# A change to a kernel

A Trainium2 kernel in raw Bass. Each change is traced through the code before it is run; then its result is given, and at the end why.

## The inputs

From the reference program:

~~~python
D_MODEL = 1024
BATCH = 1
SEQ = 256
DEPTH = 1
HEAD_DIM = 64
A_Q_HEADS = 8
A_KV_HEADS = 2
A_WINDOW = 128
B_GROUPS = ((128, 1), (512, 4), (2048, 16))
B_HEADS_PER_GROUP = 8
A_WIDTH = A_Q_HEADS * HEAD_DIM
B_WIDTH = B_HEADS_PER_GROUP * HEAD_DIM
N_BRANCHES = 2
N_BUCKETS = 32
MAX_DISTANCE = 1024
REL_HEADS = A_Q_HEADS + len(B_GROUPS) * B_HEADS_PER_GROUP
PROJ_SIZES = (A_WIDTH, A_KV_HEADS * HEAD_DIM, A_KV_HEADS * HEAD_DIM,
              len(B_GROUPS) * B_WIDTH, len(B_GROUPS) * B_WIDTH, len(B_GROUPS) * B_WIDTH,
              A_WIDTH, B_WIDTH, N_BRANCHES * D_MODEL)
IN_WIDTH = sum(PROJ_SIZES)
EPS = 1e-6
NEG_INF = -1e30
DEPTH_2 = 2
BRANCH_W = D_MODEL // 2
N_BRANCH = 3
NSA_HEADS = 8
NSA_GROUPS = 2
NSA_HPG = NSA_HEADS // NSA_GROUPS
NSA_DH = BRANCH_W // NSA_HEADS
NSA_KV = NSA_GROUPS * NSA_DH
CMP_BLOCK = 32
CMP_STRIDE = 16
CMP_HIDDEN = 2 * NSA_DH
SEL_BLOCK = 64
SEL_TOPK = 8
WINDOW = 512
Q_BLOCK = 128
RET_HEADS = 4
RET_DK = RET_DV // 2
def setup_inputs(seed=0):
    out = dict(first_inputs(seed))
    for name, value in second_inputs(seed + 1).items():
        if name != "x":
            out[name + "_2"] = value
    return out
def setup_inputs(seed=0):
    import zlib
    import numpy as np
    out = dict(_drawn_inputs(seed))
    spreads = {}
    factors = {'norm_gain': 8.0,
     'q_norm_a': 8.0,
     'k_norm_a': 8.0,
     'q_norm_b': 8.0,
     'k_norm_b': 8.0,
     'sink_a': 8.0,
     'b_merge': 8.0,
     'cmp_pe_k_2': 29.328,
     'ret_gn_2': 23.12,
     'conv_b_2': 162.706,
     'conv_ln_b_2': 51.696,
     'rel_table_2': 8.0,
     'norm_mix_2': 8.0,
     'cmp_w1_k_2': 8.0,
     'cmp_w2_k_2': 8.0,
     'cmp_pe_v_2': 8.0,
     'cmp_w1_v_2': 8.0,
     'cmp_w2_v_2': 8.0,
     'conv_w_2': 5.464,
     'conv_ln_g_2': 50.353,
     'norm_mlp_2': 8.0}
    for name, (base, spread) in spreads.items():
        noise = np.random.default_rng([zlib.crc32(name.encode()), seed]).standard_normal(out[name].shape)
        drawn = base * np.exp(spread * noise) if base else spread * noise
        out[name] = jnp.asarray(drawn.astype(out[name].dtype))
    for name, factor in factors.items():
        out[name] = (out[name] * factor).astype(out[name].dtype)
    return out
~~~

## The kernel

This version passes the check below. Parts that the changes do not touch are left out, as marked.

~~~python
from contextlib import ExitStack
import numpy as np
import concourse.bass as bass
from concourse import mybir
F32 = mybir.dt.float32
F32R = mybir.dt.float32r
ALU = mybir.AluOpType
ACT = mybir.ActivationFunctionType
AX = mybir.AxisListType
P = 128
TOKENS, D = 256, 1024
NB = TOKENS // P
KC = D // P
HD = 64
H = 8
HALF = 4 * 512
PAIRS = [0, 4, 1, 5, 2, 6, 3, 7]
SLOTS = 6
HI_SLOTS = 3
# ... lines 20 to 27 left out
TOEP = 3 * P
RUN = 2 * P
A_ROW, B_ROW = 2 * 3 * RUN, 2 * 5 * RUN
ROW = A_ROW + B_ROW + 512
# ... lines 32 to 41 left out
NORMED = ["qa", "kava", "qb0", "qb1", "qb2", "kb0", "kb1", "kb2"]
# ... lines 43 to 45 left out
FIRST_WIDE = ["ga", "gb", "mg0", "mg1", "mg2", "mg3"]
# ... lines 47 to 59 left out
FIRST_HALVES = halves_of(FIRST_PANELS, ())
# ... lines 61 to 63 left out
def transposed(name):
    return [f"{name}{b}" for b in range(NB)]
def by_columns(name):
    return [f"{name}{b}{i}" for i in range(2) for b in range(NB)]
def units_first():
    return [("A", h, 1) for h in PAIRS] + [("B", h, 2) for h in range(H)]
# ... lines 70 to 85 left out
def make_plan(panels, steps, slots, extra):
    steps = list(steps)
    plan = {}
    for p in panels:
        for s in range(KC):
            at = []
            if s in slots and steps:
                step = steps.pop(0)
                if step:
                    at.append(step)
            plan[p, s] = at + [(e, 0) for e in extra.get((p, s), [])]
    assert not steps
    return plan
FIRST_PLAN = make_plan(FIRST_WIDE, pair_steps(units_first(), 0), range(KC), {("mg2", 3): ["yA"]})
# ... lines 100 to 107 left out
def plan_tiles(plan, units):
    out = []
    for steps in plan.values():
        for e, u, *g in steps:
            if e == "S":
                out += [score_tile(units[2 * u + i], g[0]) for i in range(2)]
            elif e == "T":
                out += [f"T{units[u][0]}{units[u][1]}{g}" for g in range(units[u][2])]
            elif e in ("R0", "R2"):
                out += [e, f"R{int(e[1]) + 1}"]
            elif e in ("rot", "oR", "cv", "cz", "y", "yA"):
                out += transposed(e)
# ... lines 120 to 128 stand in the diff
def last_half(name, p, halves):
    i = [h for h, _ in halves].index(name)
    return p.startswith("cmpH") or all(q != p for _, q in halves[i + 1:])
def used_before(name, halves):
    i = [h for h, _ in halves].index(name)
# ... lines 134 to 136 left out
class Turns:
    def __init__(self, names, buffers, before=None):
        self.before = before or [0] * buffers
        self.at, count = {}, list(self.before)
        start = sum(self.before)
        for i, n in enumerate(names):
            b = (start + i) % buffers
            self.at[n] = (b, count[b])
            count[b] += 1
        self.after = count
        self.each = [c - b for c, b in zip(count, self.before)]
class Part:
    def __init__(self, tiles, panels, halves, high, names, l):
        self.turns = dict(tile=tiles, panel=panels, half=halves, high=high)
        self.halves = names
        self.l = l
    def turn(self, kind, name):
        t = self.turns[kind]
        b, before = t.at[name]
        return b, before if self.l is None else self.l * t.each[b] + before
# ... lines 157 to 166 left out
def area_map(sizes):
    at, end = {}, 0
    for name, size in sizes:
        at[name] = (end, end + size)
        end += size
    return at, end
AREA_1, END_1 = area_map([
# ... lines 174 to 178 left out
BUCKETS = 32
# ... lines 180 to 184 left out
def within(name, skip, size):
    at = AREA_2[name][0] + skip
# ... lines 187 to 198 left out
LOW_OF_BRANCH = (AREA_2["yc"], AREA_2["brT_lo"], within("L", 0, 1024))
# ... lines 200 to 204 left out
AREA = max(END_1, END_2)
def block_kernel(nc, a, out):
    ctx = ExitStack()
    with ctx:
        def sb(name, *shape):
            return ctx.enter_context(nc.sbuf_tensor(name, [P, *shape], F32))
        def sem(name):
            return ctx.enter_context(nc.semaphore(name))
# ... lines 213 to 216 left out
        ring, ring_lo = both_types("ring", SLOTS + HI_SLOTS, HALF)
        hT_hi = ctx.enter_context(nc.sbuf_tensor("hT_high", [P, KC, TOKENS], F32R))
        hT_lo = ctx.enter_context(nc.sbuf_tensor("hT_low", [P, KC, TOKENS], F32R))
# ... lines 220 to 229 left out
        area, area_r = both_types("area", AREA)
# ... lines 231 to 237 left out
        def head_bias(kind, head, odd):
            at, n = (0, 3) if kind == "A" else (A_ROW, 5)
# ... lines 240 to 245 left out
        def one(name):
            if name == "sga":
                return decay[:, :, :].rearrange("p h t -> p (h t)")
            s, e = AREA_1[name]
            return area[:, s:e]
# ... lines 251 to 253 left out
        def parts(name, at, n):
            s = name[0] + at
            return area_r[:, s:s + n]
# ... lines 257 to 278 left out
        low = stat[:, 223:224]
        rstd_sq = st(232, 2)
        rstd_half = st(234, 2)
        ident_loaded = sem("identity_loaded")
# ... lines 283 to 291 stand in the diff
        par_loaded = sem("layer_parameters_loaded")
        bmerge_loaded = sem("merge_bias_loaded")
        gain_loaded = sem("norm_gain_loaded")
        x_high = sem("operand_high_part_ready")
        En_loaded = sem("layer_bias_loaded")
        E_loaded = [sem(f"head_bias{i}_loaded") for i in range(2)]
        E_used = sem("head_bias_used")
        half_loaded = [sem(f"half{i}_loaded") for i in range(SLOTS)]
        half_used = sem("half_used")
        high_ready = sem("high_part_ready")
# ... lines 302 to 360 left out
        part_1 = Part(TILES_1, PANELS_1, HALVES_1, HIGH_1, FIRST_HALVES, None)
# ... lines 362 to 380 left out
        def width_of(name):
            return 4 * 280 if name.startswith("vsg") else 4 * 256 if name.startswith("kava") else HALF
        def places(part, n):
            if n < len(part.halves):
                name = part.halves[n][0]
                slot, before = part.turn("half", name)
                return name, slot, before, part.turns["high"].at[name][0]
            name = LAYER_HALVES[n - len(part.halves)][0]
            slot, before = HALVES_2.at[name]
            if part.l is not None:
                before = part.l * HALVES_2.each[slot] + (HALVES_2.each[slot] + before)
            return name, slot, before, HIGH_2.at[name][0]
        def past_end(part, n):
            return part.l == LAYERS - 1 and n >= len(part.halves)
        def round_half(act, part, n):
            if past_end(part, n):
                return
            name, slot, before, hi = places(part, n)
            if n >= HI_SLOTS:
# ... lines 400 to 408 stand in the diff
        def round_after(act, part, *used):
            for half in used:
                round_half(act, part, index_of(part, half) + HI_SLOTS)
        def low_half(g, part, n):
            if past_end(part, n):
                return
# ... lines 415 to 420 stand in the diff
                g.tensor_tensor(ring_lo[:, slot, w // 2:w], ring[:, slot, w // 2:w], ring_lo[:, SLOTS + hi, w // 2:w], ALU.subtract)\
                 .then_inc(low_ready, 1)
                return
            g.wait_ge(high_ready, count(part, len(FIRST_HALVES), N_HALVES, n + 1))
            g.tensor_tensor(ring_lo[:, slot, 0:w], ring[:, slot, 0:w], ring_lo[:, SLOTS + hi, 0:w], ALU.subtract).then_inc(low_ready, 1)
        def next_ready(part, i, b):
            return (0 if part.l is None else 4 * (part.l + 1)) + 2 * i + b + 1
        def sorted_columns(t, i, b):
            return t[:, 4 * i:4 * i + 4, :].rearrange("p k (i b s) -> p k b i s", b=NB, s=2)[:, :, b]
        def first_branch_parts(t):
            if t == 0:
                return (parts(AREA_1["qaT"], 0, 1024).rearrange("p (c t) -> p c t", c=4),
                        decay_r[:, :, :])
            return [parts(AREA_1["qbT"], 1024 * i, 1024).rearrange("p (c t) -> p c t", c=4) for i in range(2)]
        def branch_parts(i):
            return [parts(at, skip, 1024).rearrange("p (c t) -> p c t", c=4)
                    for at, skip in ((AREA_2["brT"], 1024 * i), (LOW_OF_BRANCH[i], 0))]
        def hidden_parts():
            return [parts(AREA_2["ffT"], 8192 * i, 8192).rearrange("p (k t) -> p k t", k=32) for i in range(2)]
# ... lines 440 to 443 left out
        def tile_sem(part, name):
            return tile_evicted[part.turn("tile", name)[0]]
        def panel_sem(part, name):
            return panel_evicted[part.turn("panel", name)[0]]
# ... lines 448 to 458 left out
        def normed_out(v, part, i):
# ... lines 460 to 487 left out
            v.sem_inc(y_ready, 1)
# ... lines 489 to 514 left out
                v.drain()
                for b in range(NB):
                    to = heads_of_group(y[:, b, :], i)
                    e = v.tensor_tensor(to, to, heads_of_group(yc[:, b, :], i), ALU.add)
                e.then_inc(y_ready, 1)
# ... lines 520 to 531 stand in the diff
                if i >= SLOTS:
                    wait_used(sp, part, part.halves[i - SLOTS][0])
                w = width_of(name)
                sp.dma_start(ring[:, slot, 0:w], source[:, 0:w]).then_inc(half_loaded[slot], 16)
            def load_first(i):
                name = FIRST_HALVES[i][0]
                load_half(part_1, name, a["w_first"][i])
# ... lines 539 to 548 stand in the diff
                load_first(i)
            sp.wait_ge(rows_stored, 16 * 3)
            Es = one("E").rearrange("p (s j) -> p s j", s=2)
            def load_bias(n):
                if n >= 2:
                    sp.wait_ge(E_used, n - 1)
                if n < 4:
                    for i in range(2):
                        for odd in range(2):
                            sp.dma_start(Es[odd:P:2, n % 2, i * TOEP:(i + 1) * TOEP], head_bias("A", n + 4 * i, odd))\
                              .then_inc(E_loaded[n % 2], 16)
                else:
                    for odd in range(2):
                        sp.dma_start(Es[odd:P:2, n % 2, 0:5 * P], head_bias("B", n - 4, odd)).then_inc(E_loaded[n % 2], 16)
            names = [h for h, _ in FIRST_HALVES]
# ... lines 564 to 567 left out
            sp.wait_ge(squares, NB)
            wait_done(sp, tile_done, part_1, "tile", "x11")
            sp.dma_start(x[:, :, :], a["x"].rearrange("(b p) d -> p b d", p=P)).then_inc(x_again, 16)
            used_at = {}
            for slot, steps in enumerate(FIRST_PLAN.values()):
# ... lines 573 to 585 left out
            sp.wait_ge(group_done, 4)
            sp.dma_start(two("En").rearrange("p (h j) -> p h j", h=H), toeplitz()).then_inc(En_loaded, 16)
            sp.dma_start(two("gain"), a["gains"][0].partition_broadcast(P)).then_inc(gain_loaded, 16)
            wait_done(sp, panel_done, part_1, "panel", "br01")
            sp.dma_start(decay[:, :, :], a["decay"]).then_inc(decay_loaded, 16)
            for i in range(SLOTS):
                name = LAYER_HALVES[i][0]
                slot = HALVES_2.at[name][0]
                wait_used(sp, part_1, FIRST_HALVES[len(FIRST_HALVES) - SLOTS + i][0])
                sp.dma_start(ring[:, slot, :], a["w_layers"][i]).then_inc(half_loaded[slot], 16)
            for l in range(LAYERS):
                part = layer(l)
                for i, (name, p) in enumerate(LAYER_HALVES):
                    if i >= SLOTS:
                        load_half(part, name, a["w_layers"][l * N_HALVES + i])
                    if name == "down0/6":
                        sp.wait_ge(squared, l * 8 + 8)
                        sp.dma_start(two("gain"), a["gains"][l + 1].partition_broadcast(P)).then_inc(gain_loaded, 16)
# ... lines 604 to 606 left out
                sp.wait_ge(panel_done[b], before + 1)
                sp.dma_start(par[:, :], a["par"][l + 1]).then_inc(par_loaded, 16)
                for i in range(SLOTS):
                    name = LAYER_HALVES[i][0]
                    slot = HALVES_2.at[name][0]
                    wait_used(sp, part, LAYER_HALVES[len(LAYER_HALVES) - SLOTS + i][0])
                    sp.dma_start(ring[:, slot, :], a["w_layers"][l * N_HALVES + (N_HALVES + i)]).then_inc(half_loaded[slot], 16)
            for b in range(NB):
                sp.wait_ge(result_ready, b + 1)
                sp.dma_start(out.rearrange("(b p) d -> b p d", p=P)[b], tok[:, b, :]).then_inc(stored, 16)
            sp.wait_ge(stored, 32)
            sp.wait_ge(par_loaded, 16 * LAYERS)
            for s in range(SLOTS):
                sp.wait_ge(half_loaded[s], 16 * (HALVES_2.after[s] + (LAYERS - 1) * HALVES_2.each[s]))
        @block.tensor
        def _(pe):
# ... lines 623 to 650 left out
            def rows_out(part, name, of, halves, width=512, plan=None, step=None, ready=None, after={}):
                ps, done = panel_for(part, name)
                for i, half in enumerate(halves):
                    if ready:
                        ready(i)
                    hi, lo = (w[:, 0:4 * width].rearrange("p (k n) -> p k n", k=4) for w in wait_parts(part, half))
# ... lines 657 to 672 left out
            def columns_out(part, name):
                ps, done = panel_for(part, name)
                for i in range(2):
                    hi, lo = (w.rearrange("p (k n) -> p k n", k=KC) for w in wait_parts(part, f"{name}/{i}"))
# ... lines 677 to 683 left out
            def columns_out_by_chunks(part, name, before_last, after):
                ps, done = panel_for(part, name)
                for group in range(2):
                    if group:
                        before_last()
                    for i in range(2):
                        hi, lo = (w.rearrange("p (k n) -> p k n", k=KC) for w in wait_parts(part, f"{name}/{i}"))
# ... lines 691 to 700 left out
            def turn(part, name, source, n=4, rows=P):
                ps, done = tile_for(part, name)
                for i in range(n):
                    mm = pe.transpose(ps[0:rows, i * P:(i + 1) * P], source(i), ident[:, :])
                mm.then_inc(done, 1)
            def turn_columns(part, name, rows, i, ready, base):
                pe.wait_ge(ready, base + (i + 1))
                for b in range(NB):
                    turn(part, f"{name}{b}{i}", lambda c: rows[:, b, (4 * i + c) * P:(4 * i + c + 1) * P])
# ... lines 710 to 712 left out
            def project_merged(part, branch, of, last_chunk, base):
                rows_out(part, branch, of, [f"{branch}/0"], after={2: lambda: turn_columns(part, "m", tok, 0, merged, base)})
# ... lines 715 to 717 left out
            def turn_next(part, i, b):
                pe.wait_ge(h_ready, next_ready(part, i, b))
                turn(part, f"n{b}{i}", lambda c: tok[:, b, (4 * i + c) * P:(4 * i + c + 1) * P])
            def turn_next_at(part, i, at):
                return {at + b: lambda b=b: turn_next(part, i, b) for b in range(NB)}
# ... lines 723 to 727 left out
            two_halves = lambda n: [f"{n}/0", f"{n}/1"]
            part = part_1
            onehot = parts(AREA_1["onehot"], 0, ROW)[0:2 * BUCKETS + 1, :].rearrange("p (t j) -> p t j", t=9)
            tabs = parts(AREA_1["tabs_parts"], 0, 40)[0:2 * BUCKETS + 1, :]
# ... lines 732 to 738 stand in the diff
                def product(k, of, w, first=False, last=False):
                    for b in range(NB):
                        mm = pe.matmul(ps[:, b, :], of[:, k, b * P:(b + 1) * P], w[:, k % 4, :], start=first, stop=last)
                    return mm
                for i in range(2):
                    ks = range(4 * i, 4 * i + 4)
                    low, high = (ring_lo[:, s, :].rearrange("p (k n) -> p k n", k=4)
                                 for s in (part.turn("half", f"qa/{i}")[0], SLOTS + part.turn("high", f"qa/{i}")[0]))
                    pe.wait_ge(x_high, 2 * i + NB)
                    if i == 0:
                        pe.wait_ge(first_high, 1)
                    else:
                        pe.wait_ge(high_ready, 2)
                    for k in ks:
# ... lines 753 to 760 stand in the diff
                    if i == 0:
                        pe.wait_ge(first_low, 1)
                    else:
                        pe.wait_ge(low_ready, 2)
                    for k in ks:
                        if k == 2:
                            pe.wait_ge(low_ready, 1)
# ... lines 768 to 776 stand in the diff
                pe.matmul(ps[0:H, :], tabs[:, t * H:(t + 1) * H], onehot[:, i, :], start=True, stop=True).then_inc(done, 1)
            staged = tok[:, :, :].rearrange("p b (s n) -> p b s n", s=2)
            def turn_heads(n):
                p = NORMED[n]
                for b in range(NB):
                    pe.wait_ge(head_normed, NB * n + b + 1)
                    turn(part, f"{p}{b}", lambda c: staged[:, b, n % 2, c * P:(c + 1) * P], n=1 if p == "kava" else 4)
            for n, p in enumerate(FIRST_PANELS[:11]):
                between = {k: lambda i=i: head_bias_row(i) for (q, k), i in BIAS_AT.items() if q == p}
                if p == "qb0":
                    between[5] = lambda: turn_heads(0)
                if p == "qa":
                    first_panel()
                else:
                    rows_out(part, p, of_h, two_halves(p), 256 if p == "kava" else 512, after=between)
                if 2 <= n <= len(NORMED):
                    turn_heads(n - 1)
            qaT, kaT = one("qaT").rearrange("p (c t) -> p c t", c=4), one("kaT")
            qbT = one("qbT").rearrange("p (g c t) -> p g c t", g=3, c=4)
            kbT = one("kbT").rearrange("p (g c t) -> p g c t", g=3, c=4)
            va = one("va").rearrange("p (b n) -> p b n", b=2)
            vb = one("vb").rearrange("p (g b n) -> p g b n", g=3, b=2)
            def head_rows(h):
                s = HD * (h // 4)
                return slice(s, s + HD), h % 4
# ... lines 802 to 824 left out
            def open_group(u, base):
                if u % GROUP == 0 and (base is not None or u):
                    pe.wait_ge(group_evicted, u // GROUP if base is None else base + u // GROUP)
# ... lines 828 to 880 left out
            for l in range(LAYERS):
# ... lines 882 to 903 left out
                def compress(i):
                    name, half = (("cmpHk", "w1k"), ("cmpHv", "w1v"))[i]
# ... lines 906 to 965 left out
                def step_layer(e, u, g=0):
                    kind, h, _ = units[u]
# ... lines 968 to 1053 left out
                def turn_last(b):
                    pe.wait_ge(z_ready, l * NB + b + 1)
                    turn(part, f"z{b}1", lambda c: x[:, b, (4 + c) * P:(5 + c) * P])
# ... lines 1057 to 1066 left out
        def _(act):
            def row_squares(b, n):
                return act.activation(tok[:, b, :], x[:, b, :], ACT.Square, accum_out=ss[:, b:b + 1]).then_inc(squares, 1)
            def evict_next(part, i, b):
                ps = tile_of(act, part, f"n{b}{i}")
                act.activation(hT_hi[:, 4 * i:4 * i + 4, b * P:(b + 1) * P], ps[:, :].rearrange("p (c t) -> p c t", c=4),
                               ACT.Copy).then_inc(x_high, 1)
            def finish_next(part):
                for b in range(NB):
                    act.wait_ge(h_ready, next_ready(part, 1, b))
                    if b:
                        act.wait_ge(squares, 2 + 4 * (0 if part.l is None else part.l + 1) + b)
                    act.activation(two("sq")[:, 0:D], x[:, b, :], ACT.Square, accum_out=ss[:, b:b + 1]).then_inc(squares, 1)
# ... lines 1080 to 1089 stand in the diff
            def evict_x(i, b):
                ps = tile_of(act, part, f"x{b}{i}")
                for c in range(4):
# ... lines 1093 to 1110 stand in the diff
            rows_b = rows[:, A_ROW:A_ROW + B_ROW].rearrange("p (s g j) -> p g s j", s=2, g=5)
            def evict_bias_row(t):
                ps = tile_of(act, part, f"bias{t}")
                if t == 8:
                    to, of = rows[:, A_ROW + B_ROW:ROW], ps[0:H, :]
                else:
                    to = rows_a[:, t] if t < 3 else rows_b[:, t - 3]
                    of = ps[0:H, :].rearrange("p (s j) -> p s j", s=2)
                act.activation(to, of, ACT.Copy).then_inc(tile_sem(part, f"bias{t}"), 1)
            def store_bias_rows():
                for last_tile, s, e in ((2, 0, A_ROW), (7, A_ROW, A_ROW + B_ROW), (8, A_ROW + B_ROW, ROW)):
                    for t in range(last_tile - 2, last_tile + 1):
                        b, before = part.turn("tile", f"bias{t}")
                        act.wait_ge(tile_evicted[b], before + 1)
                    act.dma_start(bias_rows[:, s:e], rows[:, s:e]).then_inc(rows_stored, 16)
            squares_of = one("L").rearrange("p (b n) -> p b n", b=4)
            gain = dict(qa=0, kava=1, qb0=2, qb1=2, qb2=2, kb0=3, kb1=3, kb2=3)
            def evict_heads(n):
                p = NORMED[n]
# ... lines 1130 to 1162 left out
            def step_first(e, u, g=0):
# ... lines 1164 to 1170 left out
                elif e == "T":
                    PT = one("PT").rearrange("p (s g j) -> p s g j", s=2, g=2)[:, u % 2]
                    if u >= 2:
                        wait_products(act, part, u - 2)
                    for g in range(n):
                        ps = tile_of(act, part, f"T{kind}{h}{g}")
                        act.activation(PT[:, g, :], ps[:, :], ACT.Copy).then_inc(tile_sem(part, f"T{kind}{h}{g}"), 1)
                elif e == "V" and u + 2 < len(units):
                    exp_first(u + 2)
            for n, p in enumerate(FIRST_PANELS[:17]):
                for s in range(KC):
                    if s == 4:
                        round_after(act, part, f"{p}/0")
                    elif s == 6 and p == "qb0":
                        evict_heads(0)
                    if (p, s) in BIAS_AT:
                        evict_bias_row(BIAS_AT[p, s])
                    for e in FIRST_PLAN.get((p, s), []):
                        step_first(*e)
# ... lines 1190 to 1197 stand in the diff
                        if n >= 1:
                            act.wait_ge(head_sum, NB * (n - 1) + b + 1)
                        act.activation(squares_of[:, b, 0:w], ps[:, b, 0:w], ACT.Square, scale=rstd[:, b:b + 1]).then_inc(head_sq, 1)
                elif p in ("vb0", "vb1", "vb2"):
                    g = int(p[2])
                    to = one("vb").rearrange("p (g b n) -> p g b n", g=3, b=2)
                    for b in range(NB):
                        act.activation(to[:, g, b, :], ps[:, b, :], ACT.Identity, scale=rstd[:, b:b + 1]).then_inc(panel_sem(part, p), 1)
                elif p in ("ga", "gb"):
                    to = one("mgt").rearrange("p (c b n) -> p c b n", c=4, b=2)[:, :, 1, :]
                    for b in range(NB):
                        act.activation(to[:, b + 2 * (p == "gb"), :], ps[:, b, :], ACT.Tanh, scale=rstd_half[:, b:b + 1]).then_inc(gate_tanh, 1)
                else:
                    c = int(p[2])
                    to = one("mgt").rearrange("p (c b n) -> p c b n", c=4, b=2)
                    src = tok[:, :, :].rearrange("p b (s n) -> p b s n", s=2)
                    if c == 0:
                        bg, before = part.turn("panel", "gb")
                        act.wait_ge(panel_evicted[bg], before * 2 + 2)
                    for b in range(NB):
# ... lines 1218 to 1224 stand in the diff
            def evict_merged(part, i):
                for b in range(NB):
                    ps = tile_of(act, part, f"m{b}{i}")
                    if part.l is None:
                        to, of = sorted_columns(hT_hi, i, b), ps[:, :].rearrange("p (c i s) -> p c i s", c=4, s=2)
                    else:
                        to, of = hT_hi[:, 4 * i:4 * i + 4, b * P:(b + 1) * P], ps[:, :].rearrange("p (c t) -> p c t", c=4)
                    act.activation(to, of, ACT.Copy, scale=0.5).then_inc(merged_high, 1)
            round_after(act, part, "br00/0", "br01/0", "br10/0")
            evict_merged(part, 0)
            round_after(act, part, "br11/0")
            evict_merged(part, 1)
            round_after(act, part, "wo0/0", "wo0/1", "wo1/0")
# ... lines 1238 to 1240 left out
            round_after(act, part, "wo1/1")
            for l in range(LAYERS):
                part = layer(l)
                tz = two("tz").rearrange("p (b n) -> p b n", b=2)
                round_after(act, part, "gr/0")
# ... lines 1246 to 1270 left out
                def step_layer(e, u, g=0):
                    kind, h, _ = units[u]
# ... lines 1273 to 1276 left out
                    elif e == "T":
# ... lines 1278 to 1281 left out
                        act.activation(PT, ps[:, 0:3 * P], ACT.Copy).then_inc(tile_sem(part, f"T{kind}{h}0"), 1)
# ... lines 1283 to 1313 left out
                    elif e == "PcT":
                        ps = tile_of(act, part, "PcT")
                        act.activation(two("PcT"), ps[:, :], ACT.Copy).then_inc(tile_sem(part, "PcT"), 1)
                    elif e == "y":
                        for b in range(NB):
                            ps = tile_of(act, part, f"y{b}")
                            act.activation(branch_parts(0)[0][:, :, b * P:(b + 1) * P], ps[:, :].rearrange("p (c t) -> p c t", c=4),
                                           ACT.Copy, scale=0.5).then_inc(y_high, 1)
# ... lines 1322 to 1370 left out
                for i in range(FF_PANELS):
                    round_after(act, part, f"ff{i}/0")
                    act.wait_ge(squares_full, l * 8 + (i + 1))
                    act.activation(hidden_parts()[0][:, 4 * i:4 * i + 4, :], sq[:, i % 2, :].rearrange("p (k t) -> p k t", k=4),
                                   ACT.Copy).then_inc(squares_high, 1)
# ... lines 1376 to 1388 left out
        def _(v):
            part = part_1
            v.memset(one("tabs")[2 * BUCKETS:2 * BUCKETS + 1, :], 1.0).then_inc(pad_ready, 1)
# ... lines 1392 to 1400 left out
            def bias_table_parts():
                whole, split = one("tabs"), parts(AREA_1["tabs_parts"], 0, 40)
                first_copy, second_copy, mask = slice(0, BUCKETS), slice(BUCKETS, 2 * BUCKETS), slice(2 * BUCKETS, 2 * BUCKETS + 1)
                v.wait_ge(table_loaded, 16 * 4)
                v.tensor_copy(split[first_copy, :], whole[first_copy, :]).then_inc(table_parts, 1)
                v.tensor_copy(split[mask, :], whole[mask, :]).then_inc(table_parts, 1)
                v.tensor_copy(split[second_copy, :], whole[second_copy, :])
                v.drain()
                v.tensor_tensor(split[second_copy, :], whole[second_copy, :], split[second_copy, :], ALU.subtract).then_inc(table_parts, 1)
            lows = [0]
            def lows_to(part, half):
                until = index_of(part, half) + HI_SLOTS + 1
                for n in range(lows[0], until):
                    low_half(v, part, n)
                lows[0] = until
# ... lines 1416 to 1426 left out
            def outputs_low(part, name, to, scale, base):
                for b in range(NB):
                    ps = tile_of(v, part, f"{name}{b}")
                    v.wait_ge(y_high, base + (b + 1))
                    bs = slice(b * P, (b + 1) * P)
                    v.scalar_tensor_tensor(to[1][:, :, bs], ps[:, :].rearrange("p (c t) -> p c t", c=4), scale,
                                           to[0][:, :, bs], ALU.mult, ALU.subtract).then_inc(tile_sem(part, f"{name}{b}"), 1)
            def low_tile(part, name, i, b, scale):
                ps = tile_of(v, part, f"{name}{b}{i}")
                ks, bs = slice(4 * i, 4 * i + 4), slice(b * P, (b + 1) * P)
                if part.l is None:
                    lo, of, hi = sorted_columns(hT_lo, i, b), ps[:, :].rearrange("p (c i s) -> p c i s", c=4, s=2), sorted_columns(hT_hi, i, b)
                else:
                    lo, of, hi = hT_lo[:, ks, bs], ps[:, :].rearrange("p (c t) -> p c t", c=4), hT_hi[:, ks, bs]
                v.scalar_tensor_tensor(lo, of, scale, hi, ALU.mult, ALU.subtract).then_inc(tile_sem(part, f"{name}{b}{i}"), 1)
# ... lines 1442 to 1445 left out
            def first_low_tile(i, b):
                v.wait_ge(x_high, 2 * i + b + 1)
                ps = tile_of(v, part, f"x{b}{i}")
                bs = slice(b * P, (b + 1) * P)
                for c in range(4):
                    k = 4 * i + c
# ... lines 1452 to 1469 stand in the diff
            squares_of = one("L").rearrange("p (b n) -> p b n", b=4)
            staged = tok[:, :, :].rearrange("p b (s n) -> p b s n", s=2)
            units = units_first()
            Es = one("E").rearrange("p (s j) -> p s j", s=2)
            def bias_of(u):
                return u // 2 if u < H else u - 4
            def logits_group(u, g):
                kind, h, n = units[u]
                L = one("L").rearrange("p (s b j) -> p s b j", s=2, b=2)[:, u % 2]
# ... lines 1479 to 1486 left out
                for b in range(NB):
                    init = first[:, 12 + h:13 + h] if kind == "A" else low
                    if g == 0:
                        at = backwards(P * (1 - b), TOKENS, end=TOEP * (1 + (u % 2 if kind == "A" else 0)))
                    else:
                        at = backwards(0, TOKENS, end=5 * P)
# ... lines 1493 to 1503 left out
                if kind == "B" or u % 2 == 1:
                    v.sem_inc(E_used, 1)
# ... lines 1506 to 1514 left out
            for n, p in enumerate(FIRST_PANELS[:17]):
                for s in range(KC):
                    if s == 2 and n >= 1:
                        lows_to(part, f"{FIRST_PANELS[n - 1]}/1")
                    elif s == 6:
# ... lines 1520 to 1525 stand in the diff
                        v.wait_ge(head_sq, NB * n + b + 1)
                        if n >= 1:
# ... lines 1528 to 1535 stand in the diff
                        if n >= 2:
                            tile_of(v, part, f"{NORMED[n - 2]}{b}")
                        e = v.scalar_tensor_tensor(staged[:, b, n % 2, 0:nh * HD].rearrange("p (h d) -> p h d", d=HD),
                                                   ps[:, b, 0:nh * HD].rearrange("p (h d) -> p h d", d=HD), rstd[:, b:b + 1],
                                                   hr[:, b, 0:nh].unsqueeze(2).broadcast_to([P, nh, HD]), ALU.mult, ALU.mult)
                        e.then_inc(head_normed, 1)
                        if p == "kava":
                            va = one("va").rearrange("p (b n) -> p b n", b=2)
                            v.tensor_scalar(va[:, b, :], ps[:, b, P:2 * P], rstd[:, b:b + 1], None, ALU.mult)\
                             .then_inc(panel_sem(part, p), 1)
                    if p != "kava":
                        for b in range(NB):
                            v.wait_ge(head_normed, NB * n + b + 1)
                            v.sem_inc(panel_sem(part, p), 1)
                elif p in ("ga", "gb"):
                    ps = panel_of(v, part, p)
                    i = int(p == "gb")
                    t = one("mgt").rearrange("p (c b n) -> p c b n", c=4, b=2)[:, :, 1, :]
                    to = one("sga" if p == "ga" else "sgb").rearrange("p (b n) -> p b n", b=2)
# ... lines 1555 to 1558 left out
                elif p.startswith("mg"):
# ... lines 1560 to 1572 left out
                    for b in range(NB):
                        v.wait_ge(merge_sum, NB * c + b + 1)
                        v.sem_inc(panel_sem(part, p), 1)
            def merge(part, branches, mgt, base, last_branch=None):
                for i in range(branches):
                    for c in range(2):
                        ps = panel_of(v, part, f"br{i}{c}")
                        cs = slice(c * 512, (c + 1) * 512)
# ... lines 1581 to 1599 left out
            def add_columns(part, name, c, scale=None, split=False, ready=None):
                ps = panel_of(v, part, name)
                cs = slice(c * 512, (c + 1) * 512)
                for b in range(NB):
                    if scale is None:
                        v.tensor_tensor(x[:, b, cs], x[:, b, cs], ps[:, b, :], ALU.add).then_inc(panel_sem(part, name), 1)
# ... lines 1606 to 1614 left out
            def gain_columns(part, c, b):
                cs = slice(c * 512, (c + 1) * 512)
                v.tensor_tensor(tok[:, b, cs], x[:, b, cs], two("gain")[:, cs], ALU.mult).then_inc(h_ready, 1)
# ... lines 1618 to 1625 left out
            def next_columns(part, name, c, scale=None):
                add_columns(part, name, c, scale, split=c == 1)
                if c == 0:
                    v.wait_ge(gain_loaded, 16 * (1 if part.l is None else part.l + 2))
# ... lines 1630 to 1652 left out
            for l in range(LAYERS):
# ... lines 1654 to 1752 left out
                def logits_layer(u):
                    kind, h, _ = units[u]
                    mx = mxs[u % 2]
                    L = two("L").rearrange("p (s j) -> p s j", s=2)[:, u % 2]
                    if u >= 2:
                        k2, h2, _ = units[u - 2]
                        tile_of(v, part, f"T{k2}{h2}0")
                        v.sem_inc(taken, 1)
# ... lines 1761 to 1763 left out
                    v.sem_inc(taken, 1)
# ... lines 1765 to 1858 left out
                def step_layer(e, u, g=0):
# ... lines 1860 to 1862 left out
                    elif e in ("T", "V"):
# ... lines 1864 to 1867 left out
                        if j == TAPS - 1:
                            v.sem_inc(conv_ready, 1)
# ... lines 1870 to 1887 left out
                    elif e == "oR":
                        for b in range(NB):
                            ps = tile_of(v, part, f"oR{b}")
                            hi, lo = branch_parts(1)
# ... lines 1892 to 1901 left out
                    elif e == "cv":
# ... lines 1903 to 1910 left out
                        for b in range(NB):
                            v.tensor_scalar(staged[:, b, 1, :], pss[b][:, :], cna[:, b, 0:1], crs[:, b:b + 1], ALU.subtract, ALU.mult)
                            v.drain().then_inc(tile_sem(part, f"cv{b}"), 1)
                            v.sem_inc(conv_normed, 1)
# ... lines 1915 to 1929 left out
                def conv_branch():
# ... lines 1931 to 1933 left out
                    hi, lo = parts(AREA_2["brT"], 2048, 1024), parts(LOW_OF_BRANCH[2], 0, 1024)
                    v.tensor_copy(hi, two("z"))
                    v.drain()
                    v.tensor_tensor(lo, two("z"), hi, ALU.subtract).then_inc(branch_ready, 1)
# ... lines 1938 to 1956 left out
                hi, lo = hidden_parts()
# ... lines 1958 to 1977 left out
                for i in range(FF_PANELS - 1):
                    lows_to(part, f"down0/{i}")
                update = next_columns if l < LAYERS - 1 else add_columns
                update(part, "down0", 0, rstd_sq)
                for i in (FF_PANELS - 1, FF_PANELS, FF_PANELS + 1):
                    lows_to(part, f"down{i // FF_PANELS}/{i % FF_PANELS}")
                if l < LAYERS - 1:
                    next_low(part, 0)
                for i in range(2, FF_PANELS - 1):
                    lows_to(part, f"down1/{i}")
# ... lines 1988 to 1990 left out
                lows_to(part, f"down1/{FF_PANELS - 1}")
# ... lines 1992 to 1996 left out
        @block.gpsimd
        def _(g):
            def inverse_root(to, of, scale, out_sem, shape_power):
                g.sem_inc(taken, 1)
# ... lines 2001 to 2008 stand in the diff
            g.wait_ge(rstd_root, 1)
            g.tensor_scalar(rstd_half, rstd, 0.5, None, ALU.mult).then_inc(rstd_ready, 1)
            for n, p in enumerate(NORMED):
                nh = 2 if p == "kava" else 8
# ... lines 2013 to 2067 left out
def rope_table():
    half = HD // 2
# ... lines 2070 to 2083 left out
def pack(inputs):
# ... lines 2085 to 2094 left out
    for c in range(2):
        cs = slice(512 * c, 512 * c + 512)
# ... lines 2097 to 2099 left out
    w_first = np.stack([pad_half(halves[p][int(n.split("/")[1])]) for n, p in FIRST_HALVES])
    w_layers, par = [], []
    for l in range(LAYERS):
        w = f["w_in_2"][l]
        at = dict(kc=512, vc=640, ks=768, vs=896, kw=1024, vw=1152)
# ... lines 2105 to 2112 left out
        for c in range(2):
            cs = slice(512 * c, 512 * c + 512)
# ... lines 2115 to 2136 left out
    return dict(
        x=f["x"][0], w_first=w_first, w_layers=np.stack(w_layers), par=np.stack(par),
        first=np.concatenate([by_partition(f["norm_gain"][0]), gains, np.tile(f["sink_a"][0:1], (P, 1))], 1),
        rel_bias=f["rel_bias"], rel_table=f["rel_table_2"], b_merge=f["b_merge"][0].reshape(-1),
# ... lines 2141 to 2155 left out
~~~

## The check

Each version is built for the chip and then run in the instruction-level simulator with its race detector on. The run must end, and the outputs must be finite and agree with the reference within bounds. A version can fail by a data race, a semaphore race, a deadlock, NaN or inf, wrong values, a read of memory that it has not written, or a refusal by the build. The simulator fills memory that was never written with NaN and refuses most reads of bytes that still belong to an earlier tile.

## Change 1, to the kernel above

~~~diff
--- before.py
+++ after.py
@@ -120,9 +120,9 @@
             elif e not in ("V", "ro0", "ro1"):
                 out.append(e)
     return out
-BIAS_AT = {("kava", 6): 0, ("kava", 7): 1, **{("qb0", k): k + 2 for k in range(5)}, ("qb0", 6): 7, ("qb0", 7): 8}
-FIRST_TILES = (by_columns("x") + [f"bias{i}" for i in range(7)] + transposed("qa") + ["bias7", "bias8"]
-               + [t for p in NORMED[1:] for t in transposed(p)] + plan_tiles(FIRST_PLAN, units_first())
+BIAS_AT = {**{("qb0", k): k - 2 for k in (2, 3, 4)}, ("qb0", 6): 3, ("qb0", 7): 4, **{("qb1", k): k + 5 for k in range(4)}}
+FIRST_TILES = (by_columns("x") + [f"bias{i}" for i in range(3)] + transposed("qa") + [f"bias{i}" for i in range(3, 5)]
+               + transposed("kava") + [f"bias{i}" for i in range(5, 9)] + [t for p in NORMED[2:] for t in transposed(p)] + plan_tiles(FIRST_PLAN, units_first())
                + transposed("yB") + by_columns("m") + by_columns("n"))
 LAYER_TILES = (["rs"] + plan_tiles(LAYER_PLAN, units_layer())
                + by_columns("m") + by_columns("z") + by_columns("n"))
@@ -283,9 +283,11 @@
         first_loaded = sem("first_gains_loaded")
         table_loaded = sem("bias_tables_loaded")
         onehot_loaded = sem("bucket_rows_loaded")
+        onehot_rounded = sem("bucket_rows_rounded")
         table_parts = sem("bias_table_parts_ready")
         rope_loaded = sem("rotation_loaded")
-        x_loaded = [[sem(f"columns{i}_of_x{b}_loaded") for b in range(NB)] for i in range(2)]
+        x_loaded = [sem(f"x{b}_loaded") for b in range(NB)]
+        first_half_loaded = sem("first_chunks_of_weights_loaded")
         x_again = sem("x_in_natural_order_loaded")
         first_high = sem("high_part_of_first_chunks_ready")
         first_low = sem("low_part_of_first_chunks_ready")
@@ -400,9 +402,6 @@
                 wait_used(act, part, part.halves[n - HI_SLOTS][0])
             act.wait_ge(half_loaded[slot], before * 16 + 16)
             w = width_of(name)
-            if part.l is None and n == 0:
-                act.activation(ring_lo[:, SLOTS + hi, w // 2:w], ring[:, slot, w // 2:w], ACT.Copy).then_inc(high_ready, 1)
-                return
             act.activation(ring_lo[:, SLOTS + hi, 0:w], ring[:, slot, 0:w], ACT.Copy).then_inc(high_ready, 1)
         def index_of(part, half):
             return [h for h, _ in part.halves].index(half)
@@ -415,6 +414,7 @@
             name, slot, _, hi = places(part, n)
             w = width_of(name)
             if part.l is None and n == 0:
+                g.wait_ge(first_high, 1)
                 g.tensor_tensor(ring_lo[:, slot, 0:w // 2], ring[:, slot, 0:w // 2], ring_lo[:, SLOTS + hi, 0:w // 2], ALU.subtract)\
                  .then_inc(first_low, 1)
                 g.wait_ge(high_ready, 1)
@@ -520,12 +520,9 @@
         @block.sync
         def _(sp):
             sorted_x = a["x"].rearrange("(i b s) d -> b i s d", b=NB, s=2)
-            def load_x(i):
-                for b in range(NB):
-                    cs = slice(i * 512, (i + 1) * 512)
-                    sp.dma_start(x[:, b, cs], sorted_x[b][:, :, cs]).then_inc(x_loaded[i][b], 16)
             sp.dma_start(first[:, :], a["first"]).then_inc(first_loaded, 16)
-            load_x(0)
+            sp.dma_start(x[:, 0, :], sorted_x[0]).then_inc(x_loaded[0], 16)
+            sp.dma_start(x[:, 1, :], sorted_x[1]).then_inc(x_loaded[1], 16)
             def load_half(part, name, source):
                 i = [h for h, _ in part.halves].index(name)
                 slot = part.turn("half", name)[0]
@@ -539,10 +536,18 @@
                 if name == "mg0/0":
                     sp.dma_start(one("mgt").rearrange("p (c b n) -> p c b n", c=4, b=2)[:, :, 0, :],
                                  a["b_merge"].rearrange("(c n) -> c n", c=4).partition_broadcast(P)).then_inc(bmerge_loaded, 16)
-            load_first(0)
-            load_x(1)
-            for i in range(1, SLOTS):
+            slot = part_1.turn("half", "qa/0")[0]
+            sp.dma_start(ring[:, slot, 0:HALF // 2], a["w_first"][0][:, 0:HALF // 2]).then_inc(first_half_loaded, 16)
+            sp.dma_start(ring[:, slot, HALF // 2:HALF], a["w_first"][0][:, HALF // 2:HALF]).then_inc(half_loaded[slot], 16)
+            for i in range(1, 4):
                 load_first(i)
+            sp.dma_start(one("onehot")[0:2 * BUCKETS + 1, :], a["onehot"]).then_inc(onehot_loaded, 16)
+            for i in range(4, SLOTS):
+                load_first(i)
+            for copy in range(2):
+                tabs = one("tabs")[BUCKETS * copy:BUCKETS * (copy + 1), :]
+                sp.dma_start(tabs[:, 0:32], a["rel_bias"]).then_inc(table_loaded, 16)
+                sp.dma_start(tabs[:, 32:40], a["rel_table"]).then_inc(table_loaded, 16)
             sp.dma_start(rope[:, :, :, :], a["rope"]).then_inc(rope_loaded, 16)
             sp.dma_start(par[:, :], a["par"][0]).then_inc(par_loaded, 16)
             for i in range(SLOTS, 20):
@@ -732,7 +737,7 @@
             pe.wait_ge(ident_loaded, 16)
             def turn_x(i):
                 for b in range(NB):
-                    pe.wait_ge(x_loaded[i][b], 16)
+                    pe.wait_ge(x_loaded[b], 16)
                     turn(part, f"x{b}{i}", lambda c: x[:, b, (4 * i + c) * P:(4 * i + c + 1) * P])
             def first_panel():
                 ps, done = panel_for(part, "qa")
@@ -753,8 +758,6 @@
                         if k == 2:
                             pe.wait_ge(high_ready, 1)
                         product(k, hT_hi, high, first=k == 0)
-                    if i == 0:
-                        turn_x(1)
                     columns_ready(part, "x", i)
                     for k in ks:
                         product(k, hT_lo, high)
@@ -768,9 +771,10 @@
                         mm = product(k, hT_hi, low, last=k == KC - 1)
                     mm.then_inc(half_used if i == 0 else done, 1)
             turn_x(0)
+            turn_x(1)
             def head_bias_row(i):
                 if i == 0:
-                    pe.wait_ge(onehot_loaded, 16)
+                    pe.wait_ge(onehot_rounded, 2)
                     pe.wait_ge(table_parts, 3)
                 t = (0, 0, 0, 1, 1, 1, 2, 3, 4)[i]
                 ps, done = tile_for(part, f"bias{i}")
@@ -1080,10 +1084,6 @@
                     evict_next(part, 1, b)
             part = part_1
             act.dma_start(ident[:, :], a["ident"]).then_inc(ident_loaded, 16)
-            for copy in range(2):
-                tabs = one("tabs")[BUCKETS * copy:BUCKETS * (copy + 1), :]
-                act.dma_start(tabs[:, 0:32], a["rel_bias"]).then_inc(table_loaded, 16)
-                act.dma_start(tabs[:, 32:40], a["rel_table"]).then_inc(table_loaded, 16)
             act.wait_ge(pad_ready, PADS)
             act.activation(brs[:, 0, 0:1], zero, ACT.Identity)
             act.wait_ge(first_loaded, 16)
@@ -1093,18 +1093,19 @@
                     k = 4 * i + c
                     e = act.activation(hT_hi[:, k, b * P:(b + 1) * P], ps[:, c * P:(c + 1) * P], ACT.Identity, scale=first[:, k:k + 1])
                 e.then_inc(x_high, 1)
+            for i in range(2):
+                for b in range(NB):
+                    evict_x(i, b)
+            for n in range(1, HI_SLOTS):
+                round_half(act, part, n)
             for b in range(NB):
-                evict_x(0, b)
-            round_half(act, part, 0)
-            for b in range(NB):
-                evict_x(1, b)
-            round_half(act, part, 1)
-            for b in range(NB):
+                act.wait_ge(x_loaded[b], 16)
+                row_squares(b, b)
+            def round_bucket_rows():
+                act.wait_ge(onehot_loaded, 16)
                 for i in range(2):
-                    act.wait_ge(x_loaded[i][b], 16)
-                row_squares(b, b)
-            for n in range(2, HI_SLOTS):
-                round_half(act, part, n)
+                    of = slice(AREA_1["onehot"][0] + i * ROW // 2, AREA_1["onehot"][0] + (i + 1) * ROW // 2)
+                    act.activation(area_r[0:2 * BUCKETS + 1, of], area[0:2 * BUCKETS + 1, of], ACT.Copy).then_inc(onehot_rounded, 1)
             start = AREA_1["L"][0] + 1024
             rows = area[0:H, start:start + ROW]
             rows_a = rows[:, 0:A_ROW].rearrange("p (s g j) -> p g s j", s=2, g=3)
@@ -1190,8 +1191,10 @@
                 ps = panel_of(act, part, p)
                 if n == 0:
                     act.wait_ge(rstd_ready, 1)
-                elif n == 2:
+                elif n == 3:
                     store_bias_rows()
+                if n == 0:
+                    round_after(act, part, "qa/1")
                 if n < len(NORMED):
                     for b in range(NB):
                         w = P if p == "kava" else 512
@@ -1218,7 +1221,10 @@
                         act.wait_ge(merge_sum, NB * c + NB)
                         act.activation(to[:, c, b, :], src[:, b, c % 2, :], ACT.Tanh, scale=0.5)\
                            .then_inc(merge_tanh, 1)
-                round_after(act, part, f"{p}/1")
+                if n == 0:
+                    round_bucket_rows()
+                else:
+                    round_after(act, part, f"{p}/1")
                 if 2 <= n <= len(NORMED):
                     evict_heads(n - 1)
             evict_outputs(1)
@@ -1452,18 +1458,19 @@
                     e = v.scalar_tensor_tensor(hT_lo[:, k, bs], ps[:, c * P:(c + 1) * P], first[:, k:k + 1], hT_hi[:, k, bs],
                                                ALU.mult, ALU.subtract)
                 e.then_inc(tile_sem(part, f"x{b}{i}"), 1)
+            name, slot, _, hi = places(part, 0)
+            def first_rounded(i):
+                at = slice(i * HALF // 2, (i + 1) * HALF // 2)
+                v.wait_ge(half_loaded[slot] if i else first_half_loaded, 16)
+                v.tensor_copy(ring_lo[:, SLOTS + hi, at], ring[:, slot, at]).then_inc(high_ready if i else first_high, 1)
             first_low_tile(0, 0)
-            name, slot, before, hi = places(part, 0)
-            v.wait_ge(half_loaded[slot], 16)
-            v.tensor_copy(ring_lo[:, SLOTS + hi, 0:HALF // 2], ring[:, slot, 0:HALF // 2])
-            v.drain().then_inc(first_high, 1)
+            for i in range(2):
+                first_rounded(i)
             first_low_tile(0, 1)
             low_half(v, part, 0)
             for b in range(NB):
                 first_low_tile(1, b)
-            low_half(v, part, 1)
-            bias_table_parts()
-            for n in range(2, HI_SLOTS):
+            for n in range(1, HI_SLOTS):
                 low_half(v, part, n)
             v.wait_ge(rstd_ready, 1)
             lows[0] = HI_SLOTS
@@ -1520,6 +1527,10 @@
                         lows_to(part, f"{p}/0")
                     for e in FIRST_PLAN.get((p, s), []):
                         step_first(*e)
+                if n == 0:
+                    lows_to(part, "qa/1")
+                elif n == 1:
+                    bias_table_parts()
                 if n < len(NORMED):
                     nh = 2 if p == "kava" else 8
                     for b in range(NB):
@@ -1528,8 +1539,6 @@
                             v.wait_ge(head_rstd, n)
                         v.tensor_reduce(hs[:, b, 0:nh], squares_of[:, b, 0:nh * HD].rearrange("p (h d) -> p h d", d=HD),
                                         AX.X, ALU.add).then_inc(head_sum, 1)
-                    if n == 0:
-                        lows_to(part, "qa/1")
                     ps = panel_of(v, part, p)
                     v.wait_ge(head_rstd, n + 1)
                     for b in range(NB):
@@ -2001,8 +2010,6 @@
                 g.tensor_scalar(to, of, scale, EPS, ALU.mult, ALU.add)
                 g.drain()
                 g.tensor_tensor(to, to, shape_power, ALU.pow).then_inc(out_sem, 1)
-            g.wait_ge(half_loaded[0], 16)
-            g.dma_start(parts(AREA_1["onehot"], 0, ROW)[0:2 * BUCKETS + 1, :], a["onehot"]).then_inc(onehot_loaded, 16)
             g.wait_ge(pad_ready, PADS)
             g.wait_ge(squares, 2)
             inverse_root(rstd, ss, 1.0 / D, rstd_root, half_power[:, 0:2])
~~~

### Trace

1. Hunks in order.
- Bias tile schedule: `BIAS_AT` and `FIRST_TILES` are reordered.
- Semaphores: `onehot_rounded`, per-block `x_loaded` and `first_half_loaded` are new.
- `round_half`: the special case for n == 0, which incremented `high_ready` on the Activation queue, is removed.
- `low_half`: gains a wait on `first_high`.
- Sync queue: whole-row x loads, split load of `qa/0`, onehot and table loads.
- PE: `turn_x(1)` moves ahead of the first panel, and the bias rows wait on `onehot_rounded`.
- Activation: table DMAs leave; four evictions, then `round_half` for n = 1, 2, then squares; adds `round_bucket_rows`; `store_bias_rows` moves to n == 3; `round_after` is reordered.
- Vector: `first_rounded(0)` and `first_rounded(1)`; `low_half(1)` and `low_half(2)`; `lows_to(qa/1)` and `bias_table_parts` move.
- Gpsimd: the onehot DMA is removed along with its wait on `half_loaded[0]`.

2. Bias tile order. PE meets qb0 k = 2, 3, 4 with values 0, 1, 2; `between[5]` turns qa; k = 6, 7 give 3, 4; n = 2 then turns kava; qb1 k = 0..3 give 5..8; n = 3 turns qb0. `FIRST_TILES` lists bias0-2, qa, bias3-4, kava, bias5-8, then `NORMED[2:]`. The two agree. Activation evicts bias0-2 at s = 2..4, qa at s = 6 before bias3, kava after n = 2, and bias5-8 at n = 3, s = 0..3. `store_bias_rows` then runs at n == 3, after all nine.

3. Onehot. Are the matmul operands rounded and complete? The DMA writes `one("onehot")[0:65]`; Activation waits `onehot_loaded` 16 and copies in place through `area_r`. ROW = 1536 + 2560 + 512 = 4608, in two pieces of 2304, each with one increment. PE waits `onehot_rounded` 2, which covers both. The in-place copy keeps input and output at the same elements.

4. Tables. Four DMAs of 16 give `table_loaded` 64, and `bias_table_parts` waits 16 * 4. The function now runs at n == 1 on Vector, ahead of the kava statistics. PE needs `table_parts` 3 at qb0 k = 2. Does Vector need anything of qb0 before n = 1? `lows_to("kava/0")` depends on earlier halves and roundings, so no cycle appears.

5. x loads. `x_loaded[b]` reaches 16 from one whole-row DMA. `turn_x(i)` waits `x_loaded[b]`, and `row_squares` waits it too. Each x block has one DMA on its own semaphore, so full completion is what the wait sees.

6. Later halves. Vector at n = 0 handles half 3 in `lows_to("qa/0")` at s == 6, then reaches `lows_to("qa/1")`: until = 1 + 3 + 1 = 5, so half 4. Activation rounds 3 at s == 4 and 4 right after `rstd_ready`, before the squares. Vector therefore does not wait for anything behind its own reductions. No deadlock follows.

7. `high_ready` is the remaining matter. Before, the increment for the second part of half 0 was on Activation, as were those for halves 1 and 2, so the value 1 could come only from half 0. Now Vector issues it: `v.tensor_copy(... at ...).then_inc(high_ready if i else first_high, 1)` with i = 1. Activation still issues `round_half(act, part, 1)` and `(2)`, each with `.then_inc(high_ready, 1)`. Which wait tells them apart?

8. PE at k == 2 does `pe.wait_ge(high_ready, 1)` and then streams `high[:, 2]`, columns 1024 and up of `ring_lo[:, SLOTS + hi]`, which `first_rounded(1)` writes. Value 1 is also reached when Activation finishes half 1. `round_half(1)` has n = 1 < HI_SLOTS, so it takes no used-wait; its visible wait is `half_loaded[slot]` for its own slot. The second part of `qa/0` increments a different semaphore. Issuing the qa/0 DMA first on the same queue does not close this: nothing there orders Activation's rounding of half 1 after Vector's copy.

9. Could the x tiles order it? Activation must first evict x00, x10, x01, x11. PE needs a free tile buffer for each. The buffer count is in lines left out. With three buffers, x01 is in buffer 2 and x11 reuses that of x00, which Vector frees in `first_low_tile(0, 0)`, ahead of `first_rounded`. So Activation may pass all four while Vector still waits at `first_rounded(0)` or `(1)`. With two buffers, x11 would need `first_low_tile(0, 1)`, which follows `first_rounded(1)`, and the order would close. `store_bias_rows` waits on the last three tiles of each stretch, even where only bias8 is stored, which fits three buffers. Panels take two banks each; two panels, three tiles and one group bank would make 8, though that sum cannot be confirmed from printed lines.

10. Do later waits repeat it? `pe.wait_ge(high_ready, 2)` for half 1 comes after PE's wait for `low_ready` 1, which Vector gives behind its own copy, so it is met by Vector's plus half 1. Half 1 is included, since Activation increments in order. Vector's `g.wait_ge(high_ready, 1)` in `low_half(0)` was meant to confirm its own copy; Activation's increment can meet that as well, leaving a same-engine read after write without its semaphore. The Vector page says that the pipeline flush does not make such a read safe, though `first_low_tile(0, 1)` lies between in time.

11. The new `first_high` wait in `low_half(0)` is sound: only `first_rounded(0)` increments it, with one count. PE's `first_high` 1 covers k = 0, 1 correctly.

12. Weighing. The bias schedule, table and onehot moves, x loads and rounding turns hold. The fault expected first is `high_ready` at 1, which two engines can supply with no ordering between them, so PE's k == 2 wait does not name its producer. A data race on the rounded half is the consequence; the cause is a wait that different increments can meet. The forecast is a semaphore race, with the unseen tile buffer count as the main doubt.

Verdict before the run: it fails with a semaphore race (chance of passing: 17 in 100).

### Result

The version failed with a semaphore race.

~~~text
SemaphoreRace: Activation (I-7819) increments semaphore 128:high_part_ready from 1 to 2 and is not ordered after DVE (I-9114)'s wait for it >= 1, which can be met by DVE (I-9104) (incremented it to 1) and also by this update: on hardware the wait may pass after either.
~~~

## Trying a fix

Step 10 found it: DVE I-9114 is `g.wait_ge(high_ready, 1)`, I-9104 is `first_rounded(1)`, and Activation I-7819, 1 to 2, is `round_half` 1. Activation must wait for DVE's count first; that one wait also mends PE's wait for 1 (step 8) and leaves every total.

~~~diff
--- before.py
+++ after.py
@@ -1097,4 +1097,5 @@
                 for b in range(NB):
                     evict_x(i, b)
+            act.wait_ge(high_ready, 1)
             for n in range(1, HI_SLOTS):
                 round_half(act, part, n)
~~~

Every Activation increment of `high_ready` now follows the DVE increment that the waits for 1 count, so those waits are safe. DVE reaches `first_rounded(1)` after `x_high` 1 and the two weight loads; Activation has given that count before the new wait, so no cycle forms. No count or space changes. The main risk is a second fault hidden so far, in the moved bias rows or area regions whose layout is left out. Chance of passing: 77 in 100.

The patched version passed the check.

The pass bears out that the one added wait orders Activation's counts after DVE's, with no deadlock and no second fault; the patched version was not run on a chip. It cures the fault. It gives up an overlap: the rounding of halves 1 and 2, and the `row_squares` queued behind it, now wait for `first_rounded(1)`. Placing the squares before the new wait would likely spare them that. The forecast's worry over left-out regions did not come true.

## Why change 1 failed

The message applies this rule: a wait must not be reachable through an increment that is ordered neither after the wait nor after the increments it counts. Before the change, Activation made every `high_ready` increment, so queue order alone kept the first count ahead of the later ones. The added wait restores that order across two engines.

On a chip (not run), Vector's own wait probably does no harm: the four operations of `first_low_tile(0, 1)` intervene, and the Vector page says one removes the stale read. PE could stream columns 1024 and up before they are rounded if Activation gets ahead, which depends on the tile buffer count left out.

The trace in hindsight. Steps 7, 8 and 10 decided it, and they hold. Step 12 put PE's k == 2 wait first, while the message names Vector's wait in `low_half`, which step 10 had covered. Step 9 rested on the left-out buffer count and guessed at three. The message settles that Activation's update is unordered after Vector's wait. Such an update races only when it is also unordered after the increment that the wait counts, so the message agrees with step 9 that Activation may get ahead, although it does not name the buffer count. The patched version leaves both waits as they are and orders Activation's increments behind the one they count, so PE's ambiguity is gone there too.

To carry over. When a change moves one increment of a counting semaphore to another engine, list every producer of that semaphore and check that each wait on it, including one on the new producer itself, cannot be met by an increment that is ordered neither after the wait nor after the increments that the wait counts.
